# A change to a kernel

A Trainium2 kernel in Tile for eight cores. Each change is traced through the code before it is run; then its result is given, and at the end why.

## The inputs

From the reference program:

~~~python
D_MODEL = 1024
BATCH = 1
SEQ = 1024
DEPTH = 1
CHUNK = 64
QBLOCK = 128
MIX_WIDTH = D_MODEL
DIFF_HEADS = 4
DIFF_DH = 64
DIFF_VD = 2 * DIFF_DH
FOX_HEADS = 8
FOX_DH = 64
ROPE_THETA = 500000.0
ROPE_DIM = DIFF_DH // 4
D_FF = ((8 * D_MODEL // 3 + 255) // 256) * 256
EPS = 1e-5
NEG = -1e30
DIFF_QK_W = DIFF_HEADS * 2 * DIFF_DH
DIFF_V_W = DIFF_HEADS * DIFF_VD
FOX_W = FOX_HEADS * FOX_DH
PROJ_W = 2 * DIFF_QK_W + DIFF_V_W + 3 * FOX_W + FOX_HEADS
SPLITS = (DIFF_QK_W,
          2 * DIFF_QK_W,
          2 * DIFF_QK_W + DIFF_V_W,
          2 * DIFF_QK_W + DIFF_V_W + FOX_W,
          2 * DIFF_QK_W + DIFF_V_W + 2 * FOX_W,
          2 * DIFF_QK_W + DIFF_V_W + 3 * FOX_W)
MIX_WIDTH_2 = D_MODEL
CONV_A_WIDTH = D_MODEL // 4
CONV_A_K = 3
CONV_B_WIDTH = D_MODEL // 4
CONV_B_K = 31
SB_HEAD_DIM = 64
SB_HEADS = (MIX_WIDTH_2 - CONV_A_WIDTH - CONV_B_WIDTH) // SB_HEAD_DIM
SB_WIDTH = SB_HEADS * SB_HEAD_DIM
SB_BLOCK = 128
D_FF_2 = 4 * D_MODEL
def setup_float32(seed=0):
    out = dict(first_inputs(seed))
    for name, value in second_inputs(seed + 1).items():
        if name != "x":
            out[name + "_2"] = value
    return out
def setup_float32(seed=0):
    import zlib
    import numpy as np
    out = dict(_drawn_inputs(seed))
    spreads = {}
    factors = {'lam_q2': 2.773,
     'subln_g': 3.939,
     'norm2_g': 3.525,
     'g_attn_2': 3.025,
     'b_conv_b_2': 22.937,
     'ln_b_g_2': 64.0,
     'ln_b_b_2': 64.0,
     'g_ffn_2': 11.287,
     'g_final_2': 8.032}
    for name, (base, spread) in spreads.items():
        noise = np.random.default_rng([zlib.crc32(name.encode()), seed]).standard_normal(out[name].shape)
        drawn = base * np.exp(spread * noise) if base else spread * noise
        out[name] = __import__('jax').numpy.asarray(drawn.astype(out[name].dtype))
    for name, factor in factors.items():
        out[name] = (out[name] * factor).astype(out[name].dtype)
    return out
def setup_inputs():
    return {k: jnp.asarray(v).astype(jnp.bfloat16) for k, v in setup_float32(0).items()}
~~~

## The kernel

This version passes the check below. Parts that the changes do not touch are left out, as marked.

~~~python
import contextlib
import struct
import ml_dtypes
import numpy as np
import concourse.bass as bass
from concourse import mybir
AX = ("core_a", "core_b", "hbm")
A = mybir.AluOpType
F = mybir.ActivationFunctionType
BF = mybir.dt.bfloat16
F32 = mybir.dt.float32
# ... lines 12 to 18 stand in the diff
        "w_gate": (None, None, AX),
        "w_up": (None, None, AX),
        "w_down": (None, AX, None),
        "w_ff1_2": (None, None, AX),
        "w_ff2_2": (None, AX, None),
    }
def _const_bf():
    i = np.arange(128)
    ident = np.eye(128)
    mask_d = np.where((i[None, :] // 64) <= (i[:, None] // 64), 0.0, NEG)
    mask_f = np.where(i[None, :] <= i[:, None], 0.0, NEG)
    mask_s = np.where(i[:, None] < i[None, :], 0.0, NEG)
    mask_dt = mask_d.T
    mask_ft = mask_f.T
    neg_u = np.where(i[:, None] >= i[None, :], -1.0, 0.0)
    neg_1 = -np.ones((128, 128))
    ones_d = np.full((128, 128), 1.0 / 1024)
# ... lines 36 to 44 left out
    return np.concatenate(
        [ident, mask_d, mask_f, mask_s, neg_u, neg_1, ones_d, rm, mask_dt, mask_ft, dm, hot.reshape(128, 64)], axis=1
# ... lines 47 to 50 left out
def _const_f32():
# ... lines 52 to 66 left out
    return np.concatenate([tri, ones], axis=1), np.concatenate([c, s], axis=1).astype(np.float16)
def kernel(tc, ins, outs):
    with contextlib.ExitStack() as st:
        st.enter_context(tc.manual_schedule())
        _kernel(tc, ins, outs, st)
# ... lines 72 to 78 stand in the diff
    later_d = nc.inline_tensor(_const_later(), name="later_const")
    rope_d = nc.inline_tensor(np.ascontiguousarray(rope_np), name="rope_const")
    pool = st.enter_context(tc.sbuf_pool(name="sb", bufs=1))
    wk = st.enter_context(tc.sbuf_pool(name="wk", bufs=2))
    s1c = contextlib.ExitStack()
    s1 = s1c.enter_context(tc.sbuf_pool(name="s1", bufs=1))
    pp = st.enter_context(tc.psum_pool(name="pp", bufs=8))
    def ps(shape=(128, 512), dt=F32):
        return pp.tile(list(shape), dt, name="ps", tag="ps")
# ... lines 88 to 91 left out
    rD = pool.tile([128, 8, 128], HF, name="rD")
    rF = pool.tile([128, 8, 64], HF, name="rF")
    rC = pool.tile([128, 8, 64], HF, name="rC")
    rO = pool.tile([128, 8, 64], HF, name="rO")
    rs = [pool.tile([128, 8, 512], BF, name="rs%d" % h) for h in range(2)]
    xs = s1.tile([128, 1024], BF, name="xs")
# ... lines 98 to 103 stand in the diff
    dm = cb[:, 1280:1312]
    hot = cb[:, 1312:1376].rearrange("p (a b) -> p a b", a=8)
    eps1 = pool.tile([128, 4], F32, name="eps1")
    nc.vector.memset(eps1[:, 0:1], 1e-5)
    nc.vector.memset(eps1[:, 1:2], 1e-6)
    nc.vector.memset(eps1[:, 2:3], -0.5)
    e5, e6, mhalf = eps1[:, 0:1], eps1[:, 1:2], eps1[:, 2:3]
    warm = pool.tile([128, 1], F32, name="warm")
    nc.scalar.activation(warm[:], e5, F.Sqrt)
    prm = pool.tile([56, 128], BF, name="prm")
# ... lines 114 to 117 left out
    rope = s1.tile([128, 2, 2, 512], HF, name="rope")
# ... lines 119 to 123 left out
    wi = ins["w_in"][0].rearrange("(c p) n -> p c n", p=128)
    wqk = pool.tile([128, 8, 256], BF, name="wqk", tag="wqk")
    wv = pool.tile([128, 8, 193], BF, name="wv", tag="wv")
    for j, base in enumerate((0, 512, 1536, 2048)):
        nc.sync.dma_start(out=wqk[:, :, j * 64 : (j + 1) * 64], in_=wi[:, :, bass.ds(pid * 64 + base, 64)])
    for b0 in (0, 64):
# ... lines 130 to 135 stand in the diff
            shared_outs=[hT1[:], h2T[:], rD[:], rF[:], rs[0][:], rs[1][:], rC[:], rO[:]],
            sems=24,
        )
    )
# ... lines 140 to 142 left out
    QdT = s1.tile([128, 8, 2, 64], HF, name="QdT")
    KdT = s1.tile([128, 8, 2, 64], HF, name="KdT")
    QfT = s1.tile([128, 8, 2, 64], HF, name="QfT")
    KfT = s1.tile([128, 8, 2, 64], HF, name="KfT")
    V = s1.tile([128, 8, 194], HF, name="V")
    wcr = s1.tile([35, 32], BF, name="wcr")
    nc.gpsimd.memset(wcr[:], 0.0)
    for t in (QdT, KdT, QfT, KfT):
        nc.gpsimd.memset(*fill(t[64:128].rearrange("p r a t -> p (r a t)"), 0))
# ... lines 152 to 162 stand in the diff
        if n:
            w = ps()
            for _ in range(n):
                nc.tensor.matmul(w[:], lhsT=ident, rhs=cb[:, 0:512], start=True, stop=True)
    identh = pool.tile([128, 128], HF, name="identh")
    gcol1 = pool.tile([128, 8], F32, name="gcol1")
    g1 = gcol1[:]
    sq0 = s1.tile([128, 1024], BF, name="sq0")
    ss0 = pool.tile([128, 1], F32, name="ss0")
    nc.scalar.activation(sq0[:], xs[:], F.Square, accum_out=ss0[:])
    r0 = pool.tile([128, 1], F32, name="r0")
    nc.scalar.activation(r0[:], ss0[:], F.Sqrt, bias=e5, scale=1.0 / 1024)
    nc.vector.tensor_copy(identh[:], ident)
    identh = identh[:]
    nc.vector.reciprocal(r0[:], r0[:])
    hx = s1.tile([128, 1024], HF, name="hx")
    nc.vector.tensor_scalar(out=hx[:], in0=xs[:], scalar1=r0[:], scalar2=None, op0=A.mult)
    pg1 = ps((128, 512), BF)
    nc.tensor.transpose(pg1[:, 0:8], prm[0:8, :], ident[0:8, 0:8])
    nc.vector.tensor_copy(gcol1[:], pg1[:, 0:8])
    pt = ps((128, 8, 128), HF)
    for c in range(8):
        nc.tensor.transpose(pt[:, c, :], hx[:, c * 128 : (c + 1) * 128], identh)
    for h in range(2):
# ... lines 187 to 201 stand in the diff
        load_g(k)
    nc.sync.dma_start(out=rows[:, 0:128], in_=ins["subln_g"][:, :])
    nc.sync.dma_start(out=rows[:, 128:384], in_=ins["b_conv_b_2"][:, :])
    nc.sync.dma_start(out=rows[:, 384:640], in_=ins["ln_b_g_2"][:, :])
    nc.sync.dma_start(out=rows[:, 640:896], in_=ins["ln_b_b_2"][:, :])
    nc.sync.dma_start(out=wcr[0:31, :], in_=ins["w_conv_b_2"][0, :, bass.ds(pid * 32, 32)])
    nc.sync.dma_start(out=wcr[32:35, :], in_=ins["w_conv_a_2"][0, :, bass.ds(pid * 32, 32)])
    xT = pool.tile([128, 8, 128], F32, name="xT", tag="xT")
    pt2 = ps((128, 8, 128), BF)
    for c in range(8):
        nc.tensor.transpose(pt2[:, c, :], xs[:, c * 128 : (c + 1) * 128], ident)
    nc.scalar.copy(xT[:], pt2[:])
    warmup(WARM1)
    def project(h):
        pq = ps()
        for c in range(8):
            nc.tensor.matmul(pq[:], lhsT=wqk[:, c, 0:128], rhs=hT1[:, :, c, h * 64 : h * 64 + 64], start=c == 0, stop=c == 7)
        ra = s1.tile([128, 512], HF, name="ra", tag="ra", bufs=2)
        rb = s1.tile([128, 512], HF, name="rb", tag="rb", bufs=2)
        nc.vector.tensor_tensor(out=ra[:], in0=pq[:], in1=rope[:, 0, h, :], op=A.mult)
        nc.vector.tensor_tensor(out=rb[:], in0=pq[:], in1=rope[:, 1, h, :], op=A.mult)
        pf = ps()
        for c in range(8):
            nc.tensor.matmul(pf[:], lhsT=wqk[:, c, 128:256], rhs=hT1[:, :, c, h * 64 : h * 64 + 64], start=c == 0, stop=c == 7)
        nc.scalar.activation(QfT[0:64, :, h, :], pf[0:64].rearrange("p (r t) -> p r t", r=8), F.Copy, scale=0.125)
        nc.scalar.copy(KfT[0:64, :, h, :], pf[64:128].rearrange("p (r t) -> p r t", r=8))
        pr = ps()
        nc.tensor.matmul(pr[:], lhsT=identh, rhs=ra[:], start=True, stop=False)
        nc.tensor.matmul(pr[:], lhsT=rm, rhs=rb[:], start=False, stop=True)
        nc.scalar.copy(QdT[0:64, :, h, :], pr[0:64].rearrange("p (r t) -> p r t", r=8))
        nc.vector.tensor_copy(KdT[0:64, :, h, :], pr[64:128].rearrange("p (r t) -> p r t", r=8))
    fgc = s1.tile([128, 8], F32, name="fgc")
    def vproj(j):
        pv = ps((128, 2, 256))
        for i in range(2):
            for c in range(8):
                nc.tensor.matmul(
                    pv[:, i, 0:193], lhsT=hT1[:, 2 * j + i, c, :], rhs=wv[:, c, :], start=c == 0, stop=c == 7
                )
        nc.vector.tensor_copy(fgc[:, 2 * j : 2 * j + 2], pv[:, :, 192])
        nc.scalar.copy(V[:, 2 * j : 2 * j + 2, 0:128], pv[:, :, 0:128])
        nc.vector.tensor_copy(V[:, 2 * j : 2 * j + 2, 129:193], pv[:, :, 128:192])
    class Att:
        def __init__(self, n, QT, KT, rows, mask, maskt, vlo, vn, osend):
            self.rows, self.mask, self.maskt, self.vlo, self.vn, self.osend = rows, mask, maskt, vlo, vn, osend
            self.Q, self.K = (t[:].rearrange("p r a t -> p (r a t)") for t in (QT, KT))
            self.mx = s1.tile([128, 8, 2], F32, name="mx" + n)
            self.nm = s1.tile([128, 8, 4], BF, name="nm" + n)
            self.PT = [s1.tile([128, 4 * g + 4, 512], HF, name="PT%d%s" % (g, n), tag="PT%d" % g) for g in range(2)]
        def scores(self, qt):
            n = (qt + 1) * 128
            for k, (lo, hi) in enumerate([(0, min(n, 512))] + ([(512, n)] if n > 512 else [])):
                s = ps()
                last = hi == n
                nc.tensor.matmul(
                    s[:, 0 : hi - lo], lhsT=self.Q[:, qt * 128 : n], rhs=self.K[:, lo:hi], start=True, stop=not last
                )
                if last:
                    nc.tensor.matmul(s[:, hi - lo - 128 : hi - lo], lhsT=ident, rhs=self.mask, start=False, stop=True)
# ... lines 261 to 269 stand in the diff
                nc.tensor.matmul(
                    pm[0:w, k * 128 : k * 128 + 128], lhsT=self.nm[:, 4 * g + k, 4 - w : 4], rhs=ident, start=True, stop=True
                )
            nc.scalar.copy(self.Q[64 : 64 + w, g * 512 : g * 512 + 512], pm[0:w, :])
        def probs(self, g, kts):
            for kt in kts:
                t0, t1 = max(kt * 128, g * 512), g * 512 + 512
                diag = kt >= 4 * g
                p = ps()
                nc.tensor.matmul(
                    p[:, 0 : t1 - t0], lhsT=self.K[:, kt * 128 : kt * 128 + 128], rhs=self.Q[:, t0:t1], start=True, stop=not diag
                )
                if diag:
                    nc.tensor.matmul(p[:, 0:128], lhsT=ident, rhs=self.maskt, start=False, stop=True)
                nc.scalar.activation(self.PT[g][:, kt, t0 - g * 512 : 512], p[:, 0 : t1 - t0], F.Exp)
        def values(self, qt, on_act):
            o = ps()
            vn = self.vn
            for kt in range(qt + 1):
                nc.tensor.matmul(
                    o[:, 0 : vn + 1], lhsT=self.PT[qt // 4][:, kt, (qt % 4) * 128 : (qt % 4) * 128 + 128],
                    rhs=V[:, kt, self.vlo : self.vlo + vn + 1], start=kt == 0, stop=kt == qt,
                )
            rd = s1.tile([128, 1], F32, name="rd", tag="rd", bufs=4)
            nc.vector.reciprocal(rd[:], o[:, vn : vn + 1])
            if on_act:
                nc.scalar.activation(self.osend[:, qt, :], o[:, 0:vn], F.Copy, scale=rd[:])
            else:
                nc.vector.tensor_scalar(out=self.osend[:, qt, :], in0=o[:, 0:vn], scalar1=rd[:], scalar2=None, op0=A.mult)
            return rd
# ... lines 300 to 313 stand in the diff
    wd = pool.tile([128, 3, 1024], BF, name="wd")
    for t in (wo, wg, wu, wd):
        nc.vector.memset(t[0:1, 0, 0:1], 0.0)
    nc.sync.dma_start(out=wo[:], in_=ins["w_out"][0].rearrange("(c p) n -> p c n", p=128))
    nc.sync.dma_start(out=wg[:, :, 0:352], in_=ins["w_gate"][0].rearrange("(c p) n -> p c n", p=128))
    nc.sync.dma_start(out=wu[:], in_=ins["w_up"][0].rearrange("(c p) n -> p c n", p=128))
    nc.sync.dma_start(out=wd[:, 0:2, :], in_=ins["w_down"][0, 0:256].rearrange("(c p) n -> p c n", p=128))
    nc.sync.dma_start(out=wd[0:96, 2, :], in_=ins["w_down"][0, 256:352])
    lams = pool.tile([1, 4], F32, name="lams")
# ... lines 323 to 381 stand in the diff
        out=lams[:, 0:2], in_=lamt[:].rearrange("o (a b) -> o a b", a=2), op=A.add, axis=mybir.AxisListType.X
    )
    nc.scalar.activation(lams[:, 0:2], lams[:, 0:2], F.Exp)
    nc.vector.tensor_tensor(out=lams[:, 2:3], in0=lams[:, 1:2], in1=lams[:, 0:1], op=A.subtract)
    nc.vector.tensor_scalar(out=lams[:, 2:3], in0=lams[:, 2:3], scalar1=-0.2, scalar2=None, op0=A.add)
    af.probs(1, range(2, 6))
    pb = ps()
    nc.tensor.matmul(pb[:, 0:1], lhsT=onesf[0:1, :], rhs=lams[:, 2:3], start=True, stop=True)
    nc.vector.tensor_copy(neglam, pb[:, 0:1])
    bcr = pool.tile([128, 128 + 768], F32, name="bcr")
    for lo, hi in ((0, 512), (512, 896)):
        pb = ps()
        nc.tensor.matmul(pb[:, 0 : hi - lo], lhsT=onesr[:], rhs=rows[:, lo:hi], start=True, stop=True)
        nc.vector.tensor_copy(bcr[:, lo:hi], pb[:, 0 : hi - lo])
    subg = pool.tile([128, 128], F32, name="subg")
    nc.vector.tensor_scalar(out=subg[:], in0=bcr[:, 0:128], scalar1=0.8, scalar2=None, op0=A.mult)
    gcol = pool.tile([128, 48], F32, name="gcol")
    g2, gf, ga2, gff, gfin = (gcol[:, 8 * k : 8 * k + 8] for k in range(1, 6))
    gfa = pool.tile([128, 8], F32, name="gfa")
    gps2 = ps((128, 512), BF)
    nc.tensor.transpose(gps2[:, 0:48], prm[0:48, :], ident[0:48, 0:48])
    nc.vector.tensor_copy(gcol[:], gps2[:, 0:48])
    wcr4 = pool.tile([35, 4, 32], BF, name="wcr4")
    nc.vector.tensor_copy(wcr4[:], wcr[:].unsqueeze(1).to_broadcast([35, 4, 32]))
    pw = ps((128, 1024), BF)
# ... lines 407 to 417 stand in the diff
    w2b = pool.tile([128, 8, 256], BF, name="w2b", tag="wqk")
    w2qk, w2c = w2b[:, :, 0:128], w2b[:, :, 128:256]
    w2v = pool.tile([128, 8, 193], BF, name="w2v", tag="wv")
    nc.sync.dma_start(out=w2qk[:, :, 0:64], in_=wi2[:, :, bass.ds(pid * 64 + 1280, 64)])
    nc.sync.dma_start(out=w2qk[:, :, 64:128], in_=wi2[:, :, bass.ds(pid * 64 + 1792, 64)])
    for j, base in enumerate((256, 512, 768, 1024)):
# ... lines 424 to 445 stand in the diff
        ptm = ps((128, 4, 128), HF)
        for k, ap in enumerate(first):
            nc.tensor.transpose(ptm[:, k, :], ap, identh)
        nc.vector.tensor_copy(mT[:, 0:4], ptm[:])
        pos = [ps((128, 8, 64)) for h in range(2)]
# ... lines 451 to 459 left out
        ptm2 = ps((128, 4, 128), HF)
        for k, ap in enumerate(second):
            nc.tensor.transpose(ptm2[:, k, :], ap, identh)
        nc.vector.tensor_copy(mT[:, 4:6], ptm2[:, 0:2])
        nc.scalar.copy(mT[:, 6:8], ptm2[:, 2:4])
# ... lines 465 to 468 left out
    def squares(v, tag="sqh"):
        sq = wk.tile([128, 8, 64], BF, name="sqh", tag=tag)
        nc.scalar.activation(sq[:], v, F.Square)
        return sq
    def colsum(sq, w=None):
        pn = ps()
        for c in range(8):
            nc.tensor.matmul(pn[:, 0:64], lhsT=ones_d if w is None else w[:, c, :], rhs=sq[:, c, :], start=c == 0, stop=c == 7)
        return pn
    def rstd_of(src, eps=None):
        r = wk.tile([128, 64], F32, name="rstd", tag="rstd", bufs=4)
        if eps is None:
            nc.scalar.activation(r[:], src, F.Sqrt)
        else:
            nc.scalar.activation(r[:], src, F.Sqrt, bias=eps)
        nc.vector.reciprocal(r[:], r[:])
        return r
    def scaled(v, g):
        xg = wk.tile([128, 8, 64], F32, name="xg", tag="xg")
        nc.vector.tensor_tensor(out=xg[:], in0=v, in1=bc(g, 64), op=A.mult)
        return xg
    def times(xg, r, dst):
        nc.vector.tensor_tensor(out=dst, in0=xg[:], in1=r[:].unsqueeze(1).to_broadcast([128, 8, 64]), op=A.mult)
    def halves(x):
        return [x[:, :, h * 64 : h * 64 + 64] for h in range(2)]
    def finish1(pos, x1):
        xs_, rs_ = halves(x1), halves(xT)
        sqs, xgs = [], []
        for h in range(2):
            nc.vector.tensor_tensor(out=xs_[h], in0=pos[h][:], in1=rs_[h], op=A.add)
            sqs.append(squares(xs_[h]))
            if h == 0:
                xgs.append(scaled(xs_[0], g2))
        sums = [colsum(sq) for sq in sqs]
        for h in range(2):
            r = rstd_of(sums[h][:, 0:64], e5)
            hh = wk.tile([128, 8, 64], HF, name="hh", tag="hs")
            times(xgs[h], r, hh[:])
            xchg(
                h2T[:, h].rearrange("p r c t -> p r (c t)"), hh[:].rearrange("p c t -> p (c t)"), 4 + h,
                repeat="R p f -> S p R f",
            )
            if h == 0:
                xgs.append(scaled(xs_[1], g2))
    x1T = out_proj(
        wo, [mix[:, h, :] for h in range(4)],
# ... lines 515 to 517 left out
    warmup(WARM2)
# ... lines 519 to 522 left out
    wB = pool.tile([128, 8, 32], BF, name="wB")
    wA = pool.tile([96, 32], BF, name="wA")
    def later_parameters():
        nc.vector.tensor_tensor(out=gfa[:], in0=gf, in1=ga2, op=A.mult)
        nc.vector.tensor_scalar(out=lngb[:], in0=bcr[:, 384:896], scalar1=0.5, scalar2=None, op0=A.mult)
        nc.vector.tensor_tensor(out=gf2[:], in0=gf, in1=gf, op=A.mult)
        for c in range(8):
            nc.vector.tensor_scalar(out=gw[:, c, :], in0=ones_d, scalar1=gf2[:, c : c + 1], scalar2=None, op0=A.mult)
        for i in range(4):
            b = slice(32 * i, 32 * i + 32)
            nc.vector.tensor_scalar(
                out=wcf[b, 0:8], in0=wct[b, 0:32].rearrange("p (j i) -> p j i", i=4)[:, :, i],
                scalar1=0.5, scalar2=None, op0=A.mult,
# ... lines 536 to 538 left out
        for j in range(8):
            nc.vector.tensor_scalar(out=wB[:, j, :], in0=dm, scalar1=wcf[:, j : j + 1], scalar2=None, op0=A.mult)
        nc.vector.tensor_scalar(out=wA[:], in0=dm[0:96], scalar1=wcf[0:96, 8:9], scalar2=None, op0=A.mult)
    def down(fp, w, act, ks, h, sem, hooks):
        snd = fp.tile([128, 2, 8, 4, 64], BF, name="snd", tag="snd")
        for m in range(8):
            pd = ps()
            for k, kn in enumerate(ks):
                nc.tensor.matmul(
                    pd[:], lhsT=w[0:kn, k, m * 128 : m * 128 + 128], rhs=act[0:kn, k, :], start=k == 0, stop=k == len(ks) - 1
                )
            dst, src = snd[:, m // 4, :, m % 4, :], pd[:].rearrange("p (r t) -> p r t", r=8)
            if m % 2 or h:
                nc.scalar.copy(dst, src)
            else:
                nc.vector.tensor_copy(dst, src)
            if m % 4 == 3:
                q = m // 4
                xchg(
                    rs[h][:, :, 256 * q : 256 * q + 256], snd[:, q].rearrange("p s m t -> p s (m t)"), sem + q,
                    rearrange="R p S f -> S p R f",
                )
            if m in hooks:
                hooks[m]()
    def reduce_pe(h, resT, dst, r2=None):
        for q in range(2):
# ... lines 565 to 570 left out
            if r2 is None:
                nc.vector.tensor_tensor(out=d, in0=pr[:], in1=res, op=A.add)
            else:
                nc.vector.tensor_tensor(out=d, in0=pr[:], in1=r2[:].unsqueeze(1).to_broadcast([128, 4, 64]), op=A.mult)
                nc.vector.tensor_tensor(out=d, in0=d, in1=res, op=A.add)
    class ReduceSteps:
# ... lines 577 to 579 left out
        def steps(self, lo, hi):
            d = self.dst.rearrange("p m t -> p (m t)")
            n = self.split
            for eng, a, b in ((nc.vector, 0, n), (nc.gpsimd, n, 512)):
                if a == b:
                    continue
                for r in range(lo, hi):
                    if r < 7:
                        first = rs[self.h][:, 0, a:b] if r == 0 else d[:, a:b]
                        eng.tensor_tensor(out=d[:, a:b], in0=first, in1=rs[self.h][:, r + 1, a:b], op=A.add)
            if hi == 8:
                if self.r2 is not None:
                    nc.vector.tensor_tensor(
                        out=self.dst, in0=self.dst, in1=self.r2[:].unsqueeze(1).to_broadcast([128, 8, 64]), op=A.mult
                    )
                nc.vector.tensor_tensor(
                    out=self.dst, in0=self.dst, in1=self.resT[:, :, self.h * 64 : self.h * 64 + 64], op=A.add
                )
    x2n = pool.tile([128, 8, 128], F32, name="x2n")
    x2h = [wk.tile([128, 8, 64], F32, name="x2h%d" % h, tag="x2h") for h in range(2)]
    mid = [{}, {}]
    def mid_a(h):
        mid[h]["sq"] = squares(x2h[h][:])
        xga = wk.tile([128, 8, 64], F32, name="xga", tag="xga")
        nc.vector.tensor_tensor(out=xga[:], in0=x2h[h][:], in1=bc(gfa[:], 64), op=A.mult)
        mid[h]["xga"] = xga
    def mid_b(h):
        sq = mid[h]["sq"]
        mid[h]["p1"], mid[h]["p2"] = colsum(sq), colsum(sq, gw)
    def mid_c(h):
        p1, p2 = mid[h]["p1"], mid[h]["p2"]
        u = wk.tile([128, 64], F32, name="u", tag="u")
        nc.vector.tensor_scalar(out=u[:], in0=p1[:, 0:64], scalar1=1e-6, scalar2=1e-11, op0=A.mult, op1=A.add)
        nc.vector.tensor_tensor(out=u[:], in0=u[:], in1=p2[:, 0:64], op=A.add)
        hh = wk.tile([128, 8, 64], HF, name="hh", tag="hs")
        times(mid[h]["xga"], rstd_of(u[:]), hh[:])
        xchg(hT1[:, :, :, h * 64 : h * 64 + 64], hh[:], 10 + h, repeat="R p c t -> S p R c t")
        r1 = wk.tile([128, 64], F32, name="rstd", tag="rstd", bufs=4)
        nc.scalar.activation(r1[:], p1[:, 0:64], F.Sqrt, bias=e5)
        mid[h]["r1"] = r1
    def mid_d(h):
        r1 = mid[h]["r1"]
        nc.vector.reciprocal(r1[:], r1[:])
        times(scaled(x2h[h][:], gf), r1, x2n[:, :, h * 64 : h * 64 + 64])
    fpc = contextlib.ExitStack()
    fp = fpc.enter_context(tc.sbuf_pool(name="fp", bufs=2, reuse_waits="tile"))
    red0 = ReduceSteps(0, x1T, x2h[0][:])
    for h in range(2):
        act = fp.tile([128, 4, 512], BF, name="act", tag="act")
        for m, mm in enumerate((128, 128, 96)):
            pg, pu = ps(), ps()
# ... lines 631 to 638 left out
            sg = fp.tile([128, 512], F32, name="sg", tag="sg")
            nc.scalar.activation(sg[0:mm], pg[0:mm], F.Silu)
            nc.vector.tensor_tensor(out=act[0:mm, m, :], in0=sg[0:mm], in1=pu[0:mm], op=A.mult)
            if h == 0 and m == 0:
                later_parameters()
            if h == 0 and m == 1:
                wo2 = pool.tile([128, 8, 1024], BF, name="wo2", tag="wo")
                wf2 = pool.tile([128, 4, 1024], BF, name="wf2")
                for t in (wo2, wf2):
                    nc.vector.memset(t[0:1, 0, 0:1], 0.0)
                nc.sync.dma_start(out=wo2[:], in_=ins["w_out_2"][0].rearrange("(c p) n -> p c n", p=128))
                nc.sync.dma_start(out=wf2[:], in_=ins["w_ff2_2"][0].rearrange("(c p) n -> p c n", p=128))
            if h == 1 and m:
                red0.steps(4 * m - 4, 4 * m)
            if h == 1 and m == 2:
                wf1 = pool.tile([128, 8, 512], BF, name="wf1", tag="wff1")
                nc.sync.dma_start(out=wf1[:], in_=ins["w_ff1_2"][0].rearrange("(c p) n -> p c n", p=128))
        if h == 0:
            down(fp, wd, act, (128, 128, 96), h, 6, {})
        else:
            down(
                fp, wd, act, (128, 128, 96), h, 8,
# ... lines 661 to 663 left out
    warmup(WARM3)
# ... lines 665 to 678 left out
    nc.gpsimd.memset(us[:, 0:2], 0.0)
    nc.gpsimd.memset(bs[:, 0:30], 0.0)
    nc.gpsimd.memset(us[:, 1024:1026], 0.0)
# ... lines 682 to 689 stand in the diff
            nc.tensor.matmul(pq[:], lhsT=w2qk[:, c, :], rhs=hT1[:, :, c, h * 64 : h * 64 + 64], start=c == 0, stop=c == 7)
        nc.scalar.activation(Q2T[0:64, :, h, :], pq[0:64].rearrange("p (r t) -> p r t", r=8), F.Copy, scale=0.125)
        nc.vector.tensor_copy(K2T[0:64, :, h, :], pq[64:128].rearrange("p (r t) -> p r t", r=8))
        pcx = ps()
# ... lines 694 to 696 left out
        nc.scalar.activation(th[:], pcx[96:128], F.Tanh, scale=0.5)
        ac = s3.tile([32, 512], F32, name="ac", tag="ac")
        nc.scalar.copy(ac[:], pcx[0:32])
        nc.vector.scalar_tensor_tensor(
            out=ga0[:, :, h, :], in0=th[:].rearrange("p (r t) -> p r t", r=8), scalar=1.0,
            in1=pcx[64:96].rearrange("p (r t) -> p r t", r=8), op0=A.add, op1=A.mult,
        )
        nc.vector.tensor_tensor(
            out=u0[:, :, h, :], in0=pcx[32:64].rearrange("p (r t) -> p r t", r=8),
# ... lines 706 to 713 stand in the diff
    def vproj2(j):
        pv = ps((128, 4, 128))
        for i in range(4):
# ... lines 717 to 726 left out
    def zmat(p, g, sb, stop):
# ... lines 728 to 732 left out
        if diag:
            nc.tensor.matmul(p[:, 0:128], lhsT=ident, rhs=mask_s, start=False, stop=stop)
        return t0, t1
    def softplus(g, sbs):
        for sb in sbs:
            p = ps()
            t0, t1 = zmat(p, g, sb, True)
            nc.scalar.activation(Lt[g][:, sb, t0 - g * 512 : 512], p[:, 0 : t1 - t0], F.Softplus)
    def suffixes(g):
        pz = ps()
# ... lines 743 to 749 left out
        nc.vector.scalar_tensor_tensor(out=lo, in0=pz[0:8, :], scalar=60000.0, in1=hi, op0=A.min, op1=A.subtract)
    def weights(g, sbs):
        for sb in sbs:
            p = ps()
            t0, t1 = zmat(p, g, sb, False)
            nc.tensor.matmul(p[:, 0 : t1 - t0], lhsT=neg_u, rhs=Lt[g][:, sb, t0 - g * 512 : 512], start=False, stop=True)
            nc.scalar.activation(aT[g][:, sb, t0 - g * 512 : 512], p[:, 0 : t1 - t0], F.Exp)
    oS = s3.tile([128, 8, 64], HF, name="oS")
    def values2(j):
        po = ps((128, 2, 256))
# ... lines 760 to 780 left out
    for j in range(2):
        pcv = ps((128, 4, 128))
# ... lines 783 to 790 left out
        nc.vector.tensor_tensor(
            out=cs[:, 4 * j : 4 * j + 4, 0:32], in0=pcv[:, :, 0:32], in1=ab[:, 4 * j : 4 * j + 4, :], op=A.mult
        )
# ... lines 794 to 803 stand in the diff
        in1=bcr[:, 128:384].rearrange("p (r c) -> p r c", r=8), op=A.add,
    )
    bst = pool.tile([128, 6], F32, name="bst")
# ... lines 807 to 810 left out
    nc.vector.tensor_scalar(out=rl[:], in0=mv[:, 1:2], scalar1=1e-5, scalar2=None, op0=A.add)
    nc.gpsimd.tensor_tensor(out=rl[:], in0=rl[:], in1=mhalf, op=A.pow)
    nc.vector.tensor_scalar(out=gb[:], in0=gb[:], scalar1=mv[:, 0:1], scalar2=rl[:], op0=A.subtract, op1=A.mult)
    nc.vector.tensor_tensor(out=gb[:], in0=gb[:], in1=lngb[:, 0:256], op=A.mult)
    nc.vector.tensor_tensor(out=gb[:], in0=gb[:], in1=lngb[:, 256:512], op=A.add)
    tb_ = pool.tile([128, 256], F32, name="tb_")
    nc.scalar.activation(tb_[:], gb[:], F.Tanh)
    mix2 = pool.tile([128, 512], HF, name="mix2")
    nc.vector.scalar_tensor_tensor(out=mix2[:, 256:512], in0=tb_[:], scalar=1.0, in1=gb[:], op0=A.add, op1=A.mult)
# ... lines 820 to 823 left out
    nc.scalar.activation(warm[:], mv[:, 1:2], F.Sqrt)
    s3c.close()
    h4T = h2T[:].rearrange("p a r c t -> p a (r c t)").bitcast(BF).rearrange("p a (r c t) -> p a r c t", r=8, c=8)
    warmup(WARM0)
    r2s = []
    def finish2(pos, x3):
        xs_, rs_ = halves(x3), halves(x2n)
        for h in range(2):
            xb = wk.tile([128, 8, 64], BF, name="xb", tag="hs")
            nc.vector.tensor_tensor(out=xb[:], in0=pos[h][:], in1=rs_[h], op=A.add)
            xchg(
                h4T[:, h].rearrange("p r c t -> p r (c t)"), xb[:].rearrange("p c t -> p (c t)"), 14 + h,
                repeat="R p f -> S p R f",
            )
        for h in range(2):
            nc.vector.tensor_tensor(out=xs_[h], in0=pos[h][:], in1=rs_[h], op=A.add)
        sums = [colsum(squares(xs_[h])) for h in range(2)]
        for h in range(2):
            r2 = pool.tile([128, 64], F32, name="r2_%d" % h)
            nc.vector.tensor_scalar(out=r2[:], in0=sums[h][:, 0:64], scalar1=1e-6, scalar2=None, op0=A.add)
            nc.vector.reciprocal(r2[:], r2[:])
# ... lines 845 to 849 left out
    )
    warmup(WARM2)
    x4h = [wk.tile([128, 8, 64], F32, name="x4h%d" % h, tag="x2h") for h in range(2)]
# ... lines 853 to 895 stand in the diff
                    pg[:], lhsT=wf1[:, c, m * 128 : m * 128 + 128], rhs=h4T[:, h, :, c, :], start=c == 0, stop=c == 7
                )
            rl_ = fp.tile([128, 512], F32, name="rl_", tag="sg")
            nc.scalar.activation(rl_[:], pg[:], F.Relu)
            nc.vector.tensor_tensor(out=act[:, m, :], in0=rl_[:], in1=rl_[:], op=A.mult)
# ... lines 901 to 916 stand in the diff
~~~

## The check

Each version is built for the chip and then run in the instruction-level simulator with its race detector on. The run must end, and the outputs must be finite and agree with the reference within bounds. A version can fail by a data race, a semaphore race, a deadlock, NaN or inf, wrong values, a read of memory that it has not written, or a refusal by the build. The simulator fills memory that was never written with NaN and refuses most reads of bytes that still belong to an earlier tile. Tile gives a tile its slot at its first write; tiles of one tag take their slots in the order in which the code first writes them, while other ready work may be reordered; a deadlock over slots is found when the kernel is built. The race detector takes semaphore waits and drains, with what follows from them, as order. Queue order serves between TensorE's matmuls and transposes, except in the row-tile case below; on another engine it does not order a compute instruction's write after an earlier compute instruction's read, whatever the distance. It also counts as data races, when nothing orders them, two engines on one PSUM bank and 32-partition quadrant, reads included; two matmuls from different row tiles of one tiling mode into one bank and quadrant; and two Pool instructions in which different Q7 cores both read or both write the same 16 partitions, the cores being counted from each operand's start partition. A wait on an engine's compute instruction covers its earlier compute instructions. Most reads of SBUF or PSUM bytes last written under another tensor's name are refused, padding included.

## Change 1, to the kernel above

~~~diff
--- before.py
+++ after.py
@@ -12,7 +12,7 @@
 HF = mybir.dt.float16
 GROUPS = [list(range(8))]
 NEG = -1e30
-WARM0, WARM1, WARM2, WARM3 = 4, 9, 8, 8
+WARM0, WARM1, WARM2, WARM3 = 4, 12, 14, 8
 def input_shard_spec():
     return {
         "x": (None, AX, None),
@@ -72,7 +72,6 @@
 def _kernel(tc, ins, outs, st):
     nc = tc.nc
     out = outs[0]
-    pid = nc.partition_id()
     cb_d = nc.inline_tensor(_const_bf(), name="cb_const")
     tri_np, rope_np = _const_f32()
     cf_d = nc.inline_tensor(np.ascontiguousarray(tri_np), name="cf_const")
@@ -98,6 +97,7 @@
     nc.sync.dma_start(out=xs[:], in_=ins["x"][0])
     cb = pool.tile([128, 10 * 128 + 96], BF, name="cb")
     nc.scalar.dma_start(out=cb[:], in_=cb_d[:, :])
+    pid = nc.partition_id()
     ident, mask_d, mask_f, mask_s, neg_u, neg_1, ones_d, rm, mask_dt, mask_ft = (
         cb[:, k * 128 : (k + 1) * 128] for k in range(10)
     )
@@ -130,6 +130,7 @@
         nc.sync.dma_start(
             out=rope[b0 : b0 + 16], in_=rope_d[b0 : b0 + 16, :].rearrange("p (a h t) -> p a h t", a=2, h=2)
         )
+    nc.sync.dma_start(out=wv[:, :, 0:128], in_=wi[:, :, bass.ds((pid // 2) * 128 + 1024, 128)])
     cc = st.enter_context(
         tc.collective(
             replica_groups=GROUPS,
@@ -152,11 +153,11 @@
     nc.gpsimd.memset(V[:, :, 128:129], 1.0)
     nc.gpsimd.memset(V[:, :, 193:194], 1.0)
     nc.gpsimd.memset(KdT[64:65], 1.0)
-    nc.gpsimd.memset(QfT[64:67], 1.0)
+    nc.gpsimd.memset(QfT[64:66], 1.0)
     pre = s1.tile([128, 8], F32, name="pre")
     nc.gpsimd.memset(pre[:, 0:1], 0.0)
-    c3 = s1.tile([128, 8, 4], BF, name="c3")
-    nc.gpsimd.memset(c3[:, :, 3], 1.0)
+    c3 = s1.tile([128, 8, 3], HF, name="c3")
+    nc.gpsimd.memset(c3[:, :, 2], 1.0)
     def bc(c, n):
         return c.unsqueeze(2).to_broadcast([128, 8, n])
     def warmup(n):
@@ -187,15 +188,15 @@
         hs = wk.tile([128, 8, 64], HF, name="hs", tag="hs")
         nc.vector.tensor_tensor(out=hs[:], in0=pt[:, :, h * 64 : h * 64 + 64], in1=bc(g1, 64), op=A.mult)
         xchg(hT1[:, :, :, h * 64 : h * 64 + 64], hs[:], h, repeat="R p c t -> S p R c t")
-    nc.vector.memset(wv[0:1, 0, 0:1], 0.0)
+    nc.vector.memset(wv[0:1, 0, 128:129], 0.0)
+    nc.vector.memset(wv[0:1, 0, 192:193], 0.0)
     cf = pool.tile([128, 256], F32, name="cf")
     tri, onesf = cf[:, 0:128], cf[:, 128:256]
     rows = s1.tile([1, 128 + 768 + 256 + 8], BF, name="rows")
+    nc.sync.dma_start(out=wv[:, :, 128:192], in_=wi[:, :, bass.ds(pid * 64 + 2560, 64)])
+    nc.sync.dma_start(out=wv[:, :, 192:193], in_=wi[:, :, bass.ds(pid + 3072, 1)])
     nc.sync.dma_start(out=cf[:], in_=cf_d[:, :])
     nc.sync.dma_start(out=rows[:, 1152:1153], in_=ins["b_f"][:, bass.ds(pid, 1)])
-    nc.sync.dma_start(out=wv[:, :, 0:128], in_=wi[:, :, bass.ds((pid // 2) * 128 + 1024, 128)])
-    nc.sync.dma_start(out=wv[:, :, 128:192], in_=wi[:, :, bass.ds(pid * 64 + 2560, 64)])
-    nc.sync.dma_start(out=wv[:, :, 192:193], in_=wi[:, :, bass.ds(pid + 3072, 1)])
     for k, n in enumerate(("lam_q1", "lam_q2", "lam_k1", "lam_k2")):
         nc.sync.dma_start(out=rows[:, 896 + 64 * k : 960 + 64 * k], in_=ins[n][:, :])
     for k in range(1, 6):
@@ -261,9 +262,10 @@
                 nc.vector.tensor_reduce(
                     out=self.mx[:, qt, k : k + 1], in_=s[:, 0 : hi - lo], op=A.max, axis=mybir.AxisListType.X, negate=True
                 )
-        def maxrow(self, g):
+        def rowmax(self, g):
             r = slice(4 * g, 4 * g + 4)
             nc.vector.tensor_tensor(out=self.nm[:, r, 3], in0=self.mx[:, r, 0], in1=self.mx[:, r, g], op=A.min)
+        def maxrow(self, g):
             pm = ps()
             w = self.rows
             for k in range(4):
@@ -300,14 +302,13 @@
     oD = s1.tile([128, 8, 128], HF, name="oD")
     oF = s1.tile([128, 8, 64], HF, name="oF")
     ad = Att("d", QdT, KdT, 1, mask_d, mask_dt, 0, 128, oD)
-    af = Att("f", QfT, KfT, 4, mask_f, mask_ft, 129, 64, oF)
+    af = Att("f", QfT, KfT, 3, mask_f, mask_ft, 129, 64, oF)
     nc.gpsimd.memset(ad.nm[:], 1.0)
     nc.gpsimd.memset(af.nm[:], 1.0)
     onesr = pool.tile([1, 128], BF, name="onesr")
     nc.gpsimd.memset(onesr[:], 1.0)
     project(0)
-    for j in range(4):
-        vproj(j)
+    project(1)
     wo = pool.tile([128, 8, 1024], BF, name="wo", tag="wo")
     wg = pool.tile([128, 8, 512], BF, name="wg", tag="wff1")
     wu = pool.tile([128, 8, 352], BF, name="wu")
@@ -323,59 +324,69 @@
     lamb = pool.tile([128, 2], F32, name="lamb")
     neglam, negbf = lamb[:, 0:1], lamb[:, 1:2]
     nc.vector.tensor_copy(lams[:, 3:4], rows[:, 1152:1153])
+    vproj(0)
+    ad.scores(0)
+    ad.scores(1)
+    vproj(1)
+    ad.scores(2)
     pb = ps()
     nc.tensor.matmul(pb[:, 0:1], lhsT=onesf[0:1, :], rhs=lams[:, 3:4], start=True, stop=True)
     nc.vector.tensor_scalar(out=negbf, in0=pb[:, 0:1], scalar1=-1.0, scalar2=None, op0=A.mult)
+    ad.scores(3)
+    ad.rowmax(0)
+    vproj(2)
+    ad.scores(4)
+    ad.maxrow(0)
+    vproj(3)
     sp = s1.tile([128, 8], F32, name="sp")
     nc.scalar.activation(sp[:], fgc[:], F.Softplus, scale=-1.0, bias=negbf)
-    project(1)
+    ad.probs(0, range(0, 2))
+    ad.scores(5)
     nc.vector.tensor_tensor_scan(
         out=pre[:, 1:8], data0=onesf[:, 0:7], data1=sp[:, 0:7], initial=0.0, op0=A.mult, op1=A.add
     )
+    ad.probs(0, range(2, 4))
     pc = ps()
     nc.tensor.matmul(pc[:, 0:8], lhsT=tri, rhs=sp[:], start=True, stop=False)
     nc.tensor.matmul(pc[:, 0:8], lhsT=onesf, rhs=pre[:], start=False, stop=True)
-    cr = s1.tile([128, 2, 8], F32, name="cr")
     nc.vector.tensor_copy(c3[:, :, 0], pc[:, 0:8])
-    nc.vector.tensor_tensor(out=cr[:, 0], in0=pc[:, 0:8], in1=c3[:, :, 0], op=A.subtract)
-    nc.vector.tensor_copy(c3[:, :, 1], cr[:, 0])
-    nc.vector.tensor_tensor(out=cr[:, 1], in0=cr[:, 0], in1=c3[:, :, 1], op=A.subtract)
-    nc.vector.tensor_copy(c3[:, :, 2], cr[:, 1])
-    for qt in range(5):
-        ad.scores(qt)
+    nc.vector.tensor_tensor(out=c3[:, :, 1], in0=pc[:, 0:8], in1=c3[:, :, 0], op=A.subtract)
+    ad.scores(6)
     for g in range(2):
         pk = ps()
         for k in range(4):
-            nc.tensor.matmul(pk[0:4, k * 128 : k * 128 + 128], lhsT=c3[:, 4 * g + k, :], rhs=ident, start=True, stop=True)
-        nc.scalar.copy(af.K[64:68, g * 512 : g * 512 + 512], pk[0:4, :])
-    ad.maxrow(0)
-    ad.scores(5)
-    ad.probs(0, range(0, 4))
-    ad.scores(6)
+            nc.tensor.matmul(pk[0:3, k * 128 : k * 128 + 128], lhsT=c3[:, 4 * g + k, :], rhs=ident, start=True, stop=True)
+        nc.scalar.copy(af.K[64:67, g * 512 : g * 512 + 512], pk[0:3, :])
     ad.scores(7)
+    ad.rowmax(1)
     af.scores(0)
     af.scores(1)
     ad.maxrow(1)
     af.scores(2)
+    ad.probs(1, range(0, 2))
     af.scores(3)
-    ad.probs(1, range(0, 2))
+    af.rowmax(0)
+    ad.probs(1, range(2, 3))
+    af.scores(4)
     af.maxrow(0)
-    af.scores(4)
-    ad.probs(1, range(2, 5))
+    ad.probs(1, range(3, 5))
     af.scores(5)
-    ad.probs(1, range(5, 8))
+    ad.probs(1, range(5, 7))
+    af.probs(0, range(0, 2))
+    af.scores(6)
+    ad.probs(1, range(7, 8))
+    af.probs(0, range(2, 4))
+    af.scores(7)
+    af.rowmax(1)
     for qt in range(4):
         ad.values(qt, True)
-    af.scores(6)
-    af.probs(0, range(0, 4))
-    af.scores(7)
+    af.maxrow(1)
     for qt in range(4, 8):
-        ad.values(qt, True)
+        ad.values(qt, qt % 2 == 0)
     xchg(rD[:], oD[:], 2, rearrange="R p S f -> S p R f")
-    af.maxrow(1)
+    af.probs(1, range(0, 2))
     for qt in range(4):
-        af.values(qt, qt % 2 == 0)
-    af.probs(1, range(0, 2))
+        af.values(qt, False)
     lamt = s1.tile([1, 128], F32, name="lamt")
     nc.vector.tensor_tensor(out=lamt[:], in0=rows[:, 896:1024], in1=rows[:, 1024:1152], op=A.mult)
     nc.vector.tensor_reduce(
@@ -407,11 +418,27 @@
     nc.tensor.transpose(pw[:, 0:35], wcr4[:].rearrange("p a b -> p (a b)"), ident[0:35, 0:35])
     wct = pool.tile([128, 35], F32, name="wct")
     nc.vector.tensor_copy(wct[:], pw[:, 0:35])
+    rDv = rD[:].rearrange("p (h m) f -> p h m f", m=2)
+    od = pool.tile([128, 4, 128], F32, name="od")
+    nc.vector.scalar_tensor_tensor(
+        out=od[:], in0=rDv[:, :, 1, :], scalar=neglam, in1=rDv[:, :, 0, :], op0=A.mult, op1=A.add
+    )
     af.probs(1, range(6, 8))
+    sqd = pool.tile([128, 4, 128], F32, name="sqd")
+    nc.scalar.activation(sqd[:], od[:], F.Square)
+    ssd = pool.tile([128, 4], F32, name="ssd")
+    nc.vector.tensor_reduce(out=ssd[:], in_=sqd[:], op=A.add, axis=mybir.AxisListType.X)
+    nc.vector.tensor_scalar(out=ssd[:], in0=ssd[:], scalar1=1.0 / 128, scalar2=1e-5, op0=A.mult, op1=A.add)
+    nc.gpsimd.tensor_tensor(out=ssd[:], in0=ssd[:], in1=mhalf.to_broadcast([128, 4]), op=A.pow)
+    mix = pool.tile([128, 4, 128], HF, name="mix")
     for qt in range(4, 8):
         rdl = af.values(qt, qt % 2 == 0)
     xchg(rF[:], oF[:], 3, rearrange="R p S f -> S p R f")
     nc.scalar.activation(warm[:], rdl[:], F.Sqrt)
+    for h in range(4):
+        nc.vector.scalar_tensor_tensor(
+            out=mix[:, h, :], in0=od[:, h, :], scalar=ssd[:, h : h + 1], in1=subg[:], op0=A.mult, op1=A.mult
+        )
     s1c.close()
     warmup(WARM0)
     wi2 = ins["w_in_2"][0].rearrange("(c p) n -> p c n", p=128)
@@ -424,22 +451,6 @@
         nc.sync.dma_start(out=w2c[:, :, j * 32 : (j + 1) * 32], in_=wi2[:, :, bass.ds(pid * 32 + base, 32)])
     nc.sync.dma_start(out=w2v[:, :, 0:64], in_=wi2[:, :, bass.ds(pid * 64 + 2304, 64)])
     nc.sync.dma_start(out=w2v[:, :, 64:96], in_=wi2[:, :, bass.ds(pid * 32, 32)])
-    rDv = rD[:].rearrange("p (h m) f -> p h m f", m=2)
-    od = pool.tile([128, 4, 128], F32, name="od")
-    nc.vector.scalar_tensor_tensor(
-        out=od[:], in0=rDv[:, :, 1, :], scalar=neglam, in1=rDv[:, :, 0, :], op0=A.mult, op1=A.add
-    )
-    sqd = pool.tile([128, 4, 128], F32, name="sqd")
-    nc.scalar.activation(sqd[:], od[:], F.Square)
-    ssd = pool.tile([128, 4], F32, name="ssd")
-    nc.vector.tensor_reduce(out=ssd[:], in_=sqd[:], op=A.add, axis=mybir.AxisListType.X)
-    nc.scalar.activation(ssd[:], ssd[:], F.Sqrt, bias=e5, scale=1.0 / 128)
-    nc.vector.reciprocal(ssd[:], ssd[:])
-    mix = pool.tile([128, 4, 128], HF, name="mix")
-    for h in range(4):
-        nc.vector.scalar_tensor_tensor(
-            out=mix[:, h, :], in0=od[:, h, :], scalar=ssd[:, h : h + 1], in1=subg[:], op0=A.mult, op1=A.mult
-        )
     def out_proj(w, first, second, resT, after, name, tag, ptag):
         mT = pool.tile([128, 8, 128], HF, name=ptag, tag=ptag)
         x1 = pool.tile([128, 8, 128], F32, name=name, tag=tag)
@@ -682,8 +693,6 @@
     nc.gpsimd.memset(bs[:, 1020:1056], 0.0)
     u0 = s3.tile([32, 8, 2, 64], HF, name="u0")
     ga0 = s3.tile([32, 8, 2, 64], HF, name="ga0")
-    for c in range(8):
-        nc.vector.tensor_scalar(out=wf1[:, c, :], in0=wf1[:, c, :], scalar1=gff[:, c : c + 1], scalar2=None, op0=A.mult)
     def project2(h):
         pq = ps()
         for c in range(8):
@@ -706,8 +715,6 @@
             in1=ac[:].rearrange("p (r t) -> p r t", r=8), op=A.mult,
         )
     project2(0)
-    mid_d(0)
-    mid_d(1)
     project2(1)
     V2 = s3.tile([128, 8, 64], HF, name="V2")
     ab = s3.tile([128, 8, 32], F32, name="ab")
@@ -794,10 +801,14 @@
     xchg(rC[:], cs[:], 12, rearrange="R p S f -> S p R f")
     suffixes(1)
     weights(0, range(4))
+    mid_d(0)
+    mid_d(1)
     values2(0)
     weights(1, range(4))
     values2(1)
     weights(1, range(4, 8))
+    for c in range(8):
+        nc.vector.tensor_scalar(out=wf1[:, c, :], in0=wf1[:, c, :], scalar1=gff[:, c : c + 1], scalar2=None, op0=A.mult)
     gb = pool.tile([128, 256], F32, name="gb")
     nc.vector.tensor_tensor(
         out=gb[:].rearrange("p (r c) -> p r c", r=8), in0=rC[:, :, 32:64],
@@ -853,43 +864,44 @@
     fin = [{}, {}]
     def fin_a(h):
         fin[h]["sq"] = squares(x4h[h][:])
-        fin[h]["xg"] = scaled(x4h[h][:], gfin)
+        xb = wk.tile([128, 8, 64], BF, name="xb", tag="hs")
+        nc.vector.tensor_tensor(out=xb[:], in0=x4h[h][:], in1=bc(gfin, 64), op=A.mult)
+        fin[h]["xb"] = xb
     def fin_b(h):
-        fin[h]["p"] = colsum(fin[h]["sq"])
-    def fin_c(h):
-        hh = wk.tile([128, 8, 64], HF, name="hh", tag="hs")
-        times(fin[h]["xg"], rstd_of(fin[h]["p"][:, 0:64], e6), hh[:])
-        fin[h]["hh"] = hh
+        pn = ps()
+        for c in range(8):
+            nc.tensor.matmul(pn[0:64, 0:1], lhsT=fin[h]["sq"][:, c, :], rhs=ones_d[:, 0:1], start=c == 0, stop=c == 7)
+        r = wk.tile([64, 1], F32, name="rfin", tag="rfin")
+        nc.scalar.activation(r[:], pn[0:64, 0:1], F.Sqrt, bias=e6[0:64])
+        nc.vector.reciprocal(r[:], r[:])
+        fin[h]["r"] = r
     outv = out[0].rearrange("(r a t) d -> a t r d", a=2, t=64)
     yb = [
         b.bitcast(BF).rearrange("p (r d) -> p r d", r=8)
         for b in (hT1[0:64].rearrange("p a b c -> p (a b c)"), h2T[0:64].rearrange("p a b c d -> p (a b c d)"))
     ]
     def fin_d(h):
-        hh = fin[h]["hh"]
         for q in range(h + 1):
             n = 8 // (h + 1)
-            py = ps((128, 1024), HF)
+            py = ps((128, 1024), BF)
             for c in range(n):
-                nc.tensor.transpose(py[0:64, c * 128 : c * 128 + 128], hh[:, q * n + c, :], identh)
+                nc.tensor.transpose(py[0:64, c * 128 : c * 128 + 128], fin[h]["xb"][:, q * n + c, :], ident)
+            if q == 0:
+                fin_b(h)
             y = wk.tile([64, n * 128], BF, name="y%d" % h, tag="y%d" % h, bufs=h + 1)
-            nc.vector.tensor_copy(y[:], py[0:64, 0 : n * 128])
+            if q == 0:
+                nc.vector.tensor_scalar(out=y[:], in0=py[0:64, 0 : n * 128], scalar1=fin[h]["r"][:], scalar2=None, op0=A.mult)
+            else:
+                nc.scalar.activation(y[:], py[0:64, 0 : n * 128], F.Copy, scale=fin[h]["r"][:])
             ys = yb[h][:, :, q * n * 128 : (q + 1) * n * 128]
             xchg(ys, y[:], 18 + 2 * h + q, repeat="R p f -> S p R f")
-            if h:
-                nc.sync.dma_start(out=outv[1][:, :, q * n * 128 : (q + 1) * n * 128], in_=ys)
-    def store0():
-        nc.gpsimd.tensor_copy(yb[0][0:1, 0, 0:1], yb[0][0:1, 0, 0:1])
-        nc.sync.dma_start(out=outv[0], in_=yb[0])
+            nc.sync.dma_start(out=outv[h][:, :, q * n * 128 : (q + 1) * n * 128], in_=ys)
     fpc = contextlib.ExitStack()
     fp = fpc.enter_context(tc.sbuf_pool(name="fp2", bufs=2, reuse_waits="tile"))
     red0 = ReduceSteps(0, x3T, x4h[0][:], r2s[0], 320)
     for h in range(2):
         act = fp.tile([128, 4, 512], BF, name="act", tag="act")
         for m in range(4):
-            if h == 1 and m == 3:
-                fin_b(0)
-                fin_c(0)
             pg = ps()
             for c in range(8):
                 nc.tensor.matmul(
@@ -901,16 +913,15 @@
             if h == 1 and m == 1:
                 red0.steps(0, 3)
             if h == 1 and m == 2:
-                red0.steps(3, 8)
+                red0.steps(3, 6)
+            if h == 1 and m == 3:
+                red0.steps(6, 8)
                 fin_a(0)
         if h == 0:
             down(fp, wf2, act, (128,) * 4, h, 16, {})
         else:
-            fin_d(0)
-            down(fp, wf2, act, (128,) * 4, h, 22, {7: store0})
+            down(fp, wf2, act, (128,) * 4, h, 22, {3: lambda: fin_d(0)})
     fpc.close()
     reduce_pe(1, x3T, x4h[1][:], r2s[1])
     fin_a(1)
-    fin_b(1)
-    fin_c(1)
     fin_d(1)
~~~

### Trace

1. The diff in order.
 - `WARM1`, `WARM2` go to 12 and 14: more warm-up matmuls into one `ps` tile each.
 - `pid` is taken after the `cb` load.
 - `wv[:, :, 0:128]` is loaded before the collective. The other two `wv` loads move up and get one memset each.
 - `QfT[64:66]`, `c3` as fp16 `[128, 8, 3]`, `af` rows 4 to 3, `cr` gone.
 - `maxrow` is split into `rowmax` and `maxrow`.
 - `project`, `vproj`, `scores`, `probs` and `values` are re-interleaved. This touches the `ps` slots and tags `PT0`, `PT1`, `rd`.
 - `od`, `sqd`, `ssd`, `mix` move before `s1c.close()`, and the root becomes a Pool `pow`.
 - `mid_d` and the `wf1` scaling move later.
 - The final norm becomes a token-wise `[64, 1]` scale, `store0` goes, and `fin_d(0)` becomes a hook. Exchange indices 18, 20, 21 stay.

2. `pid` and `wv`. The printed uses of `pid` all follow `cb`; lines 88 to 91 are left out. The three `wv` loads cover 0:128, 128:192 and 192:193, which are the 193 columns `vproj` reads. The memsets touch element 128 and element 192 of partition 0, and each is followed by the load that overwrites it. The early load shares no byte with them. Closed.

3. Do the bias rows still match? `af.K[64:67]` gets the transposed `c3`: c0, residual, 1. Before `maxrow`, Q rows 64 and 65 are 1 and row 66 is 0 from the `fill`. After it, `nm[:, ..., 4 - w : 4]` with w = 3 is columns 1 to 3, that is 1, 1, negated maximum. Row 66 of K is 1, so the maximum is subtracted as intended. The `c3` columns 0 and 1 come from vector writes, column 2 from the Pool memset, all before the `pk` matmuls. fp16 plus an fp16 residual carries about 22 bits, so finite sums keep their precision. An fp16 stationary operand with bf16 `ident` mixes types as `lhsT=rm` with `rhs=rb` does. Closed.

4. Does `rowmax` precede each `maxrow`, with all its scores done? `ad.rowmax(0)` follows scores 0 to 3, and `ad.maxrow(0)` follows scores 4. `ad.rowmax(1)` follows `ad.scores(7)`. `af` has the same form. `ad.scores(5)` reads Q columns 640 to 767, while `maxrow(0)` writes 0 to 511. `af.scores(4)` likewise reads 512 and up. Coverage of `ad.probs(1, ...)` is 0-2, 2-3, 3-5, 5-7, 7-8, so all eight key tiles. `af.probs(0, ...)` is 0-2 and 2-4. Nothing is missing.

5. Which slots do the probabilities use? `Att.__init__` has `s1.tile([128, 4 * g + 4, 512], HF, name="PT%d%s" % (g, n), tag="PT%d" % g)`, and `s1` was opened with `bufs=1`. No `bufs` is given on this line, unlike `ra` or `rd`. So `ad.PT[0]` and `af.PT[0]` share the single slot of tag `PT0`; `PT1` is shared in the same way. The first write of `af.PT[0]` can start only after the last read of `ad.PT[0]`.
 The last readers of `ad.PT[0]` are the matmuls of `ad.values(0)` to `ad.values(3)`, through `self.PT[qt // 4]`.
 - Before: `ad.values(qt, True)` for 0 to 3, then `af.scores(6)`, then `af.probs(0, range(0, 4))`. The slot is free by then.
 - After: `af.probs(0, range(0, 2))` follows `ad.probs(1, range(5, 7))`, and `ad.values(0..3)` comes only after `af.rowmax(1)`.
 The new tile is therefore written, in code order, ahead of every read of the old one. For `PT1`, `ad.values(4..7)` still precedes `af.probs(1, range(0, 2))`, so that tag closes.

6. Can the queues get past this? Take each engine in code order; the kernel runs under `tc.manual_schedule()`. ScalarE reaches the Exp for `af` key tile 0 and waits for the `PT0` slot. TensorE is not stopped at once. Its next PSUM tiles are:
 - p for `af` key tiles 0 and 1 (two);
 - two tiles of `af.scores(6)`, drained by VectorE;
 - p for `ad` key tile 7 (third held);
 - p for `af` key tiles 2 and 3 (fourth and fifth held);
 - two tiles of `af.scores(7)`, drained by VectorE;
 - o for `ad.values(0)`, `(1)`, `(2)`, `(3)`.
 The p tiles are drained by ScalarE Exp behind the blocked one. The o tiles have `on_act` True, so their final read is also ScalarE, behind it; the vector reciprocal does not release them.
 Pool `pp` has `bufs=8`. Five p tiles plus o0, o1, o2 make eight. o3 needs a ninth slot. The matmuls of `ad.values(3)` cannot start, `ad.PT[0]` is never released, and the Exp never starts. In the written order, nothing behind the Exp can drain a bank.

7. Would a builder that moves ready work escape? If the ready Exp of `ad` key tile 7 and the ScalarE evacuations of `ad.values(0..3)` were placed ahead of the blocked Exps, only four p tiles would be held. Four slots would remain, `ad.values(3)` would finish and `PT0` would free. That escape requires the scheduler to overtake the written ScalarE order. How far `tc.manual_schedule()` allows this is not visible in the printed lines. Its name and the hand interleaving point to the written order. The cycle is real in that order and possible to dodge otherwise.

8. `od` to `mix`. `neglam` and `subg` are computed before their uses, and `rD` has been exchanged. `pow` on GpSimd has all operands in SBUF: `ssd` and `mhalf` broadcast to `[128, 4]`. (mean + 1e-5) to the power -0.5 equals the old root and reciprocal. Closed.

9. `mid_d` late. `x2h`, `r1` and `x2n`: the four `rstd` tiles of `mid_c` fill the tag's four buffers, and no printed request follows before `mid_d`. `x4h`, sharing tag `x2h`, is written later. The `wf1` scaling still comes before the second feed-forward. Both close.

10. Final norm. `pn[0:64, 0:1]` sums `sq[:, c, :]` against a 1/1024 column: a per-token mean over 8 x 128 channels. `bias=e6[0:64]` matches the 64 partitions. `py` is bf16, as is `xb`, so the transposes match in dtype. `r` is an SBUF `[64, 1]` scalar for both the vector and the ScalarE scale. `red0` runs 0-3, 3-6, 6-8: every add once, the tail once. The hook runs after `xchg` 22, and the store of `outv[0]` now takes the same path as that of `outv[1]`. bf16 `xb` adds one rounding of about 2^-9, small against a bf16 output.

11. Weighing. The value changes hold. The first fault met is the single `PT0` slot: `af.probs(0, ...)` asks for it ahead of the `ad.values(0..3)` that release it, and ScalarE plus eight PSUM slots close the ring. A slot deadlock is found at the build. The forecast is a deadlock, with some room left for a scheduler that reorders the ScalarE work.

Verdict before the run: it deadlocks (chance of passing: 30 in 100).

### Result

The version deadlocked.

~~~text
concourse.bass_interp.DeadlockException: Deadlock detected!
Tile PT0f_257 (needed by I-578, InstActivation from kernel.py::286) is waiting for a slot of tag 'PT0' of pool 's1' (bufs=1); all of that tag's slots are held by PT0d_253.
Tile ps_628 (needed by I-629, InstMatmult from kernel.py::291) is waiting for a slot of tag 'ps' (without tag= or offset=, a tile's tag is its name) of pool 'pp' (bufs=8); all of that tag's slots are held by ps_575, ps_579, ps_590, ps_594, ps_598, ps_610, ps_615, ps_621.
If the tiles on a line above must be live at the same time, raise bufs= for their tag or give some of them another tag.
Core 0, ins I-582, InstActivation from kernel.py::286 deadlocked waiting for instruction I-578, InstActivation from kernel.py::286 to start in instruction I-582
Core 0, ins I-593, InstActivation from kernel.py::286 deadlocked waiting for instruction I-582, InstActivation from kernel.py::286 to start in instruction I-593
Core 0, ins I-614, InstActivation from kernel.py::298 deadlocked waiting for instruction I-601, InstActivation from kernel.py::286 to start in instruction I-614
Core 0, ins I-620, InstActivation from kernel.py::298 deadlocked waiting for instruction I-614, InstActivation from kernel.py::298 to start in instruction I-620
Core 0, ins I-627, InstActivation from kernel.py::298 deadlocked waiting for instruction I-620, InstActivation from kernel.py::298 to start in instruction I-627
Core 0, ins I-630, InstMatmult from kernel.py::291 deadlocked waiting for instruction I-629, InstMatmult from kernel.py::291 to start in instruction I-630
Core 0, ins I-631, InstMatmult from kernel.py::291 deadlocked waiting for instruction I-630, InstMatmult from kernel.py::291 to start in instruction I-631
Core 0, ins I-632, InstMatmult from kernel.py::291 deadlocked waiting for instruction I-631, InstMatmult from /op
~~~

## Trying a fix

Steps 5 and 6 found this. I-578, the first Exp into PT0f_257, waits on PT0d_253. ps_575 to ps_598 are the five p tiles; ps_610, ps_615 and ps_621 are o0 to o2. I-629 of ad.values(3) needs ps_628, the ninth.

~~~diff
--- before.py
+++ after.py
@@ -373,4 +373,6 @@
     af.scores(5)
     ad.probs(1, range(5, 7))
+    for qt in range(4):
+        ad.values(qt, True)
     af.probs(0, range(0, 2))
     af.scores(6)
@@ -379,6 +381,4 @@
     af.scores(7)
     af.rowmax(1)
-    for qt in range(4):
-        ad.values(qt, True)
     af.maxrow(1)
     for qt in range(4, 8):
~~~

All readers of ad.PT[0] now precede the first writer of af.PT[0]. Their inputs, ad.probs(0, ...) and the four vproj calls, are earlier still. At most two p tiles and four o tiles are open there, six of eight, and ScalarE drains them in order; rd has four slots. PT1 keeps its order, and no space is added. The remaining risk is a second fault, in the left-out exchange code or the late norm, that the build deadlock hid. Chance of passing: 83 in 100.

The patched version passed the check.

The run confirms that the order now builds and that the checked outputs hold; the patched version was not run on a chip. The patch cures the fault. It gives up placing `ad.values(0)` to `ad.values(3)` behind the first half of the `af` probabilities and `af.scores(7)`. The forecast's "At most two p tiles" is too low: tiles of `ad.probs(1, range(3, 5))` and `af.scores(5)` may still be open.

## Why change 1 failed

The message and the code give the rule: with one buffer, a tag's slot passes on only after the old tile's last reader, so that reader must not wait behind the new tile's writer. The kernel before the change shared the same tag. It was protected because `ad.values(qt, True)` for 0 to 3 stood before `af.probs(0, range(0, 4))`.

On a chip. The build stops while the instructions are being ordered, so no program exists and nothing reaches a chip.

The trace in hindsight. Step 5 decided it by finding the shared slot and the reversed order, and step 6 closed the ring; its count agrees with the eight holders printed.

Step 7 left open how far `tc.manual_schedule()` lets ready work overtake. The result settles that ScalarE kept the written order here, since I-593 waits for I-582. Step 2 depended on left-out lines 88 to 91, and step 3 on the body of `fill`. Steps 8 to 10 found the value changes sound; the patched version keeps them and passes.

To carry over. When work that shares a tag is re-interleaved, find for each new tile the old tile whose slot it takes, and check whether all the readers of the old one are issued before the first writer of the new one. If they are not, follow what those readers still need while the writer is blocked: under `tc.manual_schedule()`, its engine's later instructions, and the PSUM slots that only those instructions release. It deadlocks if a reader needs one that cannot come.
